# A change to a kernel

A Trainium2 kernel in raw Bass. Each change is traced through the code before it is run; then its result is given, and at the end why.

## The inputs

From the reference program:

~~~python
D_MODEL = 1024
BATCH = 1
SEQ = 256
DEPTH = 1
N_META = 16
D_MIX = D_MODEL
D_HYENA = D_MIX // 2
D_HGRN = D_MIX - D_HYENA
HYENA_ORDER = 2
SHORT_CONV = 3
FILTER_EMB = 33
FILTER_BANDS = (FILTER_EMB - 1) // 2
FILTER_HIDDEN = 64
DECAY_TARGET = 1e-2
FAST_DECAY_PCT = 0.3
SLOW_DECAY_PCT = 1.5
HGRN_HEAD_DIM = 128
HGRN_HEADS = D_HGRN // HGRN_HEAD_DIM
CHUNK = 64
N_GROUPS = 8
EXPERTS_PER_GROUP = 8
N_EXPERTS = N_GROUPS * EXPERTS_PER_GROUP
TOP_K = 2
D_EXPERT = D_MODEL // 2
MOE_BLOCK = 128
D_HYENA_PROJ = (HYENA_ORDER + 1) * D_HYENA
D_HGRN_PROJ = 5 * D_HGRN
D_IN_PROJ = D_HYENA_PROJ + D_HGRN_PROJ
EPS = 1e-6
DEPTH_2 = 2
N_MEM = 256
N_BRANCH = 5
BRANCH_WIDTH = D_MODEL // 2
N_HEADS = 4
HEAD_DIM = BRANCH_WIDTH // N_HEADS
SB_BLOCK = 128
GMLP_BLOCK = 128
GM_GROUPS = 4
CONV_WIDTH = 4
ROPE_BASE = 10000.0
_first_inputs = second_inputs
_narrow_inputs = second_inputs
_drawn_inputs = setup_inputs
def setup_inputs(seed=0):
    out = dict(first_inputs(seed))
    for name, value in second_inputs(seed + 1).items():
        if name != "x":
            out[name + "_2"] = value
    return out
def setup_inputs(seed=0):
    import zlib
    import numpy as np
    out = dict(_drawn_inputs(seed))
    spreads = {}
    factors = {'lb_bwd': 4.615,
     'b_fgate_2': 26.088,
     'hgrn_norm': 3.975,
     'filt_freq': 3.375,
     'hyena_norm': 2.772,
     'norm_ffn': 3.011}
    for name, (base, spread) in spreads.items():
        noise = np.random.default_rng([zlib.crc32(name.encode()), seed]).standard_normal(out[name].shape)
        drawn = base * np.exp(spread * noise) if base else spread * noise
        out[name] = jnp.asarray(drawn.astype(out[name].dtype))
    for name, factor in factors.items():
        out[name] = (out[name] * factor).astype(out[name].dtype)
    return out
~~~

## The kernel

This version passes the check below. Parts that the changes do not touch are left out, as marked.

~~~python
import math
from contextlib import ExitStack
import numpy as np
import concourse.bass as bass
from concourse import mybir
F32 = mybir.dt.float32
I32 = mybir.dt.int32
ALU = mybir.AluOpType
ACT = mybir.ActivationFunctionType
AX = mybir.AxisListType.X
P = 128
D = 1024
KD = D // P
SEQ = 256
META = 16
T = META + SEQ
HALF = D // 2
# ... lines 18 to 27 left out
NE, NG, EPG = 64, 8, 8
CAP = 32
GRP = 4
NGRP = NE // GRP
FE = HALF
LAYERS = 2
NH, HD = 4, 128
# ... lines 35 to 45 left out
WSLOT = 4096
LN_EXP = "natural_log_exp_and_others"
RING = 6
# ... lines 49 to 55 left out
HEAD_SUMS = ((3, 0), (3, 1), (2, 1), (6, 0))
RING2 = 3
SLOT2 = (2, 0, 1)
UNIT_GROUPS = [("gm_v",), ("sb_v",), ("sb_q",), ("sb_k",), ("mem_k",), ("sb_z", "xa_q"), ("mem_v",), ("xa_z",), ("ml_q", "ml_k"),
               ("ml_v",), ("ml_o",), ("ml_z",), ("rt_q", "rt_k"), ("rt_v",), ("gm_u",), ("rt_z", "gm_z")]
MEM_GROUPS = (("mem_k",), ("mem_v",))
ON_TOKENS = ("mem_v", "sb_v", "ml_v", "rt_v", "gm_v")
MERGE_ORDER = (4, 0, 1, 3, 2)
SHARED_W = 28300
class Pack:
    def __init__(self):
        self.parts, self.at, self.n = [], {}, 0
    def add(self, name, a):
        a = np.asarray(a, np.float32)
        full = np.zeros((P, a.shape[1]), np.float32)
        full[: a.shape[0]] = a
        self.at[name] = (self.n, a.shape[1])
        self.parts.append(full)
        self.n += a.shape[1]
    def array(self):
        return np.ascontiguousarray(np.concatenate(self.parts, axis=1))
def tiles_of(a):
    out = np.zeros((3 * P, a.shape[1]), np.float32)
    out[: a.shape[0]] = a
    return out.reshape(3, P, -1).transpose(1, 0, 2).reshape(P, -1)
def shape_constants():
    c = Pack()
    i = np.arange(P)
    c.add("ident", np.eye(P))
    c.add("ones", np.ones((P, P)))
    c.add("before", i[:, None] < i[None, :])
    c.add("notbefore", i[:, None] >= i[None, :])
    c.add("keymask", np.concatenate([i[:, None] < np.arange(SEQ)[None, :], i[:, None] < i[None, :]], axis=1))
    s = np.arange(P)
    t = np.arange(CHH)
    c.add("causal", s[:, None] <= t[None, :])
    c.add("anticausal", s[:, None] >= t[None, :])
    half = HD // 2
    inv = (np.float32(10000.0) ** (-(np.arange(half, dtype=np.float32) / np.float32(half)))).astype(np.float32)
    c.add("inv_freq", np.concatenate([-inv, inv])[:, None])
# ... lines 96 to 101 stand in the diff
    return c
def layer_constants():
    c = Pack()
    i = np.arange(P)
    earlier = np.zeros((P, SEQ))
    earlier[:, :P] = np.where(i[:, None] <= i[None, :], 0.0, -BIG)
    c.add("causal_neg", earlier)
    lg = np.log(1.0 - 2.0 ** (-5.0 - np.arange(NH)))
    weight = np.zeros((P, NH, 3 * P))
    for at, kt, qs in ((0, 0, np.arange(SEQ)), (SEQ, 1, np.arange(P, SEQ))):
        ks = kt * P + i
        age = qs[None, :] - ks[:, None]
        w = np.where((qs // CH)[None, :] >= (ks // CH)[:, None], np.exp(lg[:, None, None] * np.abs(age)[None]) * SCALE, 0.0)
        weight[:, :, at:at + len(qs)] = w.transpose(1, 0, 2)
    c.add("rt_weight", weight.reshape(P, -1))
    return c
def filter_constants():
    c = Pack()
    th = np.pi * (2 * np.arange(NF) + 1) / (2 * T)
    ang = np.arange(T)[:, None] * th[None, :]
    none = np.zeros((T, NFP - NF))
    c.add("cos", tiles_of(np.concatenate([np.cos(ang), none], axis=1)))
    c.add("sin", tiles_of(np.concatenate([np.sin(ang), none], axis=1)))
    icos, isin = np.cos(ang).T / T, np.sin(ang).T / T
    c.add("icos", np.concatenate([icos[0:P], icos[P:2 * P]], axis=1))
    c.add("isin", np.concatenate([isin[0:P], isin[P:2 * P]], axis=1))
    rest = np.zeros((P, T))
    for i, part in enumerate((icos, isin, -icos, isin)):
        rest[32 * i:32 * i + NF - 2 * P] = part[2 * P:]
    c.add("irest", rest)
    return c
def filter_features():
    c = Pack()
    f = np.float32
    pos = np.arange(T, dtype=f)
    t = (pos / f(T - 1)).astype(f)
    bands = np.linspace(1e-4, 15, 16, dtype=f)
    ang = (f(2.0 * math.pi / T) * pos[:, None] * bands[None, :]).astype(f)
# ... lines 140 to 144 left out
def cols(v):
    v = np.asarray(v)
    return v.reshape(-1, P).T
def first_params(a):
# ... lines 149 to 158 left out
    c.add("filt_b1", np.asarray(a["filt_b1"]).T)
    c.add("filt_b2", np.asarray(a["filt_b2"]).T)
    c.add("filt_freq", np.asarray(a["filt_freq"]).T)
    return c
def layer_params(a, l):
# ... lines 164 to 169 left out
    c.add("b_i", np.asarray(a["b_igate_2"][l])[:, None])
    c.add("b_f", np.concatenate([np.zeros(FG, np.float32), np.asarray(a["b_fgate_2"][l])])[:, None])
    return c
class Chain:
    def __init__(self, eng, sem):
        self.eng, self.sem, self.base, self.n = eng, sem, 0, 0
    def tick(self, ins):
        self.n += 1
        ins.then_inc(self.sem, 1)
    def link(self, ins):
        self.tick(ins)
        self.eng.wait_ge(self.sem, self.base + self.n)
    def turn(self, i, per, start):
        self.base, self.n = start + i * per, 0
# ... lines 184 to 201 left out
        last = pe.matmul(out, ones, squares[:, k, :], start=(k == 0), stop=(k == n - 1))
    last.then_inc(done, 1)
def norm_rstd(act, chain, out, total, width, eps, done):
    chain.link(act.activation(out, total, ACT.Ln, bias=eps, scale=1.0 / width))
    act.activation(out, out, ACT.Exp, scale=-0.5).then_inc(done, 1)
def build_program(nc, d, spot):
    with ExitStack() as ctx:
        named = {}
        def sem(name):
            if name not in named:
                named[name] = nc.alloc_semaphore(name)
            return named[name]
        ring = ctx.enter_context(nc.sbuf_tensor("ring", [P, RING, WSLOT], F32))
# ... lines 215 to 217 left out
        ps = ctx.enter_context(nc.psum_tensor("ps", [P, 8, 512], F32))
# ... lines 219 to 221 left out
        param1 = lay.take(sum(w for _, w in spot["first"].values()))
# ... lines 223 to 230 left out
        def C(name, rows=P):
            at, w = spot["shape"][name]
            return const[0:rows, at:at + w]
        def P1(name, i=None, rows=P):
            at, w = spot["first"][name]
            return param1[0:rows, at:at + w] if i is None else param1[0:rows, at + i:at + i + 1]
        ident, ones, eps = C("ident"), C("ones"), C("eps")
# ... lines 238 to 244 left out
        scratch = ring[:, RING - 2:RING, :].rearrange("p a b -> p (a b)")
# ... lines 246 to 249 left out
        assert m2.at <= 2 * WSLOT
# ... lines 251 to 325 left out
        spare = ring[:, RING2:RING, :].rearrange("p a b -> p (a b)")
# ... lines 327 to 351 left out
        assert lw.at <= (RING - RING2) * WSLOT
# ... lines 353 to 359 left out
        assert lw.at <= (RING - RING2) * WSLOT
# ... lines 361 to 382 left out
        def unit_slot(u):
            return ring[:, SLOT2[u % RING2], :]
        def layer_unit(sp, u):
            width = 3072 if any(plan.merge_unit <= u < plan.out_unit for plan in plans) else WSLOT
            sp.dma_start(unit_slot(u)[:, 0:width], d["w_layers"][u, :, 0:width]).then_inc(w3_in[u % RING2], 16)
        def layers_sync(sp):
# ... lines 389 to 392 left out
            for k in range(0, KD, 2):
                sp.wait_ge(sem("x_out"), (LAYERS - 1) * KD + k + 2)
                sp.dma_start(out[:, k:k + 2, :], x_tok[:, k:k + 2, :]).then_inc(sem("out"), 16)
            sp.wait_ge(sem("out"), 16 * KD // 2)
        def layers_pe(pe):
            for plan in plans:
# ... lines 399 to 474 left out
                for hd in range(NH):
# ... lines 476 to 480 left out
                    pe.matmul(bank[:, 0:3 * P], C("notbefore"), sb_sp, start=True, stop=False, skip_group_check=True)
# ... lines 482 to 621 left out
        def layers_act(act):
# ... lines 623 to 625 left out
            for plan in plans:
# ... lines 627 to 629 left out
                def take(name, i, dst, scale=None):
# ... lines 631 to 635 left out
                    ins = act.copy(dst, src) if scale is None else act.mul(dst, src, scale)
                    ins.then_inc(sem(f"job_out{j % 2}"), 1)
# ... lines 638 to 641 left out
                if l == 0:
                    for k in range(KD):
                        act.activation(an[:, k, :], x_tok[:, k, :], ACT.Square, scale=P1("norm_final", k)).then_inc(sem("sq_pre"), 1)
                        act.activation(post_sq[:, k, :], x_tok[:, k, :], ACT.Square).then_inc(sem("sq_last"), 1)
                else:
                    for k in range(KD):
                        act.wait_ge(sem("x_out"), (l - 1) * KD + k + 1)
                        act.mul(x_gain[:, k, :], x_tok[:, k, :], P2(l, "norm_pre", k)).then_inc(sem("x_gain"), 1)
                        act.activation(an[:, k, :], x_tok[:, k, :], ACT.Square).then_inc(sem("sq_pre"), 1)
# ... lines 651 to 657 left out
                norm_rstd(act, lc, rstd[:, 0:SEQ], ps[:, 3, 0:SEQ], D, eps if l else C("eps_squared"), sem("pre_r"))
                if l == 0:
                    norm_rstd(act, lc, esig[:, 0, :], ps[:, 3, SEQ:2 * SEQ], D, eps, sem("final_r"))
# ... lines 661 to 663 left out
                for m in range(2):
                    j = job("gm_v", m)
                    job_done(act, j)
                    ins = act.activation(gm_v[:, m, :], ps[:, bank_of("gm_v", j), :], ACT.Gelu_apprx_tanh, scale=pre_col[:, m:m + 1])
                    ins.then_inc(sem(f"job_out{j % 2}"), 1)
# ... lines 669 to 765 left out
                for half in range(2):
                    act.dma_start(xr(rt_turned)[64 * half:64 * half + 64, :], rt_qk[64 - 64 * half:128 - 64 * half, :]).then_inc(sem("in_turned"), 16)
# ... lines 768 to 797 left out
                norm_rstd(act, lc, rstd[:, 0:SEQ], ps[:, 2, 0:SEQ], D, eps, sem("post_r"))
        def layers_dve(dve):
            vc = Chain(dve, sem("dve_layer_chain"))
            link, tick = vc.link, vc.tick
            link(dve.tensor_scalar(mean_of, ones, 1.0 / P, None, ALU.mult))
            for plan in plans:
# ... lines 804 to 818 left out
                if l == 0:
                    for k in range(KD):
                        dve.tensor_scalar(x_gain[:, k, :], x_tok[:, k, :], P1("norm_final", k), P2(l, "norm_pre", k), ALU.mult, ALU.mult).then_inc(sem("x_gain"), 1)
# ... lines 822 to 826 left out
                for k in range(1, KD):
                    w("sq_pre", KD, k + 1)
                    ins = dve.tensor_tensor(an[:, 0, :], an[:, 0, :], an[:, k, :], ALU.add)
                    if k < KD - 1 or l == 0:
                        link(ins)
                    else:
                        ins.then_inc(sem("pre_sum"), 1)
# ... lines 834 to 838 left out
                link(dve.tensor_scalar(keyneg, C("keymask"), BIG, -BIG, ALU.mult, ALU.add))
# ... lines 840 to 843 left out
                else:
                    dve.wait_ge(sem("final_r"), 1)
                    for k in range(KD):
                        dve.scalar_tensor_tensor(x_tok[:, k, :], x_tok[:, k, :], P1("norm_final", k), esig[:, 0, :], ALU.mult, ALU.mult).then_inc(sem("x_kept"), 1)
# ... lines 848 to 852 left out
                tick(dve.memset(gm_st[:, :, 6:8], 0.0))
                tick(dve.bn_aggr(gm_mv[:, 0, :], gm_st[:, 0, 0:6]))
                dve.bn_aggr(gm_mv[:, 1, :], gm_st[:, 1, 0:6]).then_inc(sem("gm_var"), 1)
                w("in_layer", 32, 32)
                tick(dve.memset(gm_ws[CH:P, :, 0:CH], 0.0))
# ... lines 858 to 860 left out
                link(dve.tensor_tensor(gm_v, gm_v, gm_rows[:, 0, :].unsqueeze(1).to_broadcast([P, 2, HALF]), ALU.mult))
                dve.tensor_tensor(gm_v, gm_v, gm_rows[:, 1, :].unsqueeze(1).to_broadcast([P, 2, HALF]), ALU.add).then_inc(sem("gm_n"), 1)
                w("gm_ps", 1, 1)
                for g in range(4):
                    dve.tensor_tensor(y_all[:, 2, g, :].rearrange("p (n t) -> p n t", n=2), ps[:, 6 + g // 2, (g % 2) * SEQ:(g % 2 + 1) * SEQ].rearrange("p (n t) -> p n t", n=2),
                                      gm_rows[:, 2, g * P:(g + 1) * P].unsqueeze(1).to_broadcast([P, 2, P]), ALU.add).then_inc(sem("gm_mix"), 1)
                def sb_softplus(hd):
                    w("sb_ln", NH, hd + 1)
                    link(dve.scalar_tensor_tensor(sb_sp, sb_z[:, hd % 2, :], 0.0, sb_sp, ALU.max, ALU.add))
                    dve.tensor_tensor(sb_sp, sb_sp, C("keymask"), ALU.mult).then_inc(sem("sb_sp"), 1)
# ... lines 871 to 886 left out
                def xa_max(hd):
                    w("xl_ps", NH, hd + 1)
                    mx = xa_s[:, 2 * hd, 0:2]
                    link(dve.tensor_reduce(mx, ps[:, 2 + hd % 2, :].rearrange("p (s m) -> p s m", s=2), AX, ALU.max))
                    dve.tensor_scalar(mx, mx, -SCALE, None, ALU.mult).then_inc(sem("xa_max"), 1)
                def xa_share(hd):
# ... lines 893 to 896 left out
                    dve.tensor_tensor(p_, p_, sm.unsqueeze(2).to_broadcast([P, 2, SEQ]), ALU.mult).then_inc(sem("xa_p"), 1)
                def convolve(name, hd):
# ... lines 899 to 902 left out
                    for t in range(1, 4):
                        ins = dve.scalar_tensor_tensor(dst, wide[:, i, t:t + SEQ], P2(l, tap, 4 * t + hd), dst, ALU.mult, ALU.add)
                        if i == 7 and t == 3:
                            ins.then_inc(sem("ml_conv"), 1)
                        else:
                            link(ins)
# ... lines 909 to 927 left out
                tick(dve.tensor_tensor(xr(ml_q), xr(ml_q), wide_flat[:, 0:4 * SEQ], ALU.mult))
                link(dve.scalar_tensor_tensor(xr(ml_k), xr(ml_k), SCALE, wide_flat[:, 4 * SEQ:8 * SEQ], ALU.mult, ALU.mult))
                dve.nop().then_inc(sem("ml_qk"), 1)
                def centre_values(name, v, sums, done):
                    for m in range(2):
                        evacuated(dve, job(name, m))
                        heads = v[:, m, :].rearrange("p (h n) -> p h n", h=NH)
                        link(dve.tensor_reduce(sums[:, m, :], heads, AX, ALU.add))
                        dve.scalar_tensor_tensor(heads, sums[:, m, :].unsqueeze(2).to_broadcast([P, NH, HD]), -1.0 / HD, heads, ALU.mult, ALU.add).then_inc(sem(done), 1)
# ... lines 937 to 943 left out
                link(dve.tensor_tensor_scan(g3, C("zeros", 4), g2, 0.0, ALU.add, ALU.add))
                dve.tensor_tensor(g0, g0, g3, ALU.subtract).then_inc(sem("mg_r"), 1)
                w("mg_r", 2, 1)
                link(dve.tensor_tensor_scan(g4, C("zeros", 4), g0, 0.0, ALU.add, ALU.max))
                tick(dve.tensor_scalar(ml_rows[0:4, 0:SEQ], g4, -1.0, None, ALU.mult))
# ... lines 949 to 983 left out
                for i in range(4):
                    t, qk = (v.rearrange("p (h t) -> p h t", t=SEQ)[:, 2 * i:2 * i + 2, :] for v in (xr(rt_turned), rt_qk))
                    tick(dve.tensor_tensor(t, t, rope[:, 0:1, :].to_broadcast([P, 2, SEQ]), ALU.mult))
                    link(dve.tensor_tensor(qk, qk, rope[:, 1:2, :].to_broadcast([P, 2, SEQ]), ALU.mult))
# ... lines 988 to 1028 left out
                for i in range(1, KD):
                    w("post_sq", KD, i + 1)
                    ins = dve.tensor_tensor(post_sq[:, 0, :], post_sq[:, 0, :], post_sq[:, i, :], ALU.add)
                    if i < KD - 1:
                        link(ins)
                    else:
                        ins.then_inc(sem("post_sum"), 1)
                w("post_r", 1, 1)
                for k in range(0, KD, 2):
                    tick(dve.scalar_tensor_tensor(post[:, k, :], post[:, k, :], P2(l, "norm_post", k), rstd[:, 0:SEQ], ALU.mult, ALU.mult))
                    link(dve.scalar_tensor_tensor(post[:, k + 1, :], post[:, k + 1, :], P2(l, "norm_post", k + 1), rstd[:, 0:SEQ], ALU.mult, ALU.mult))
                    for i in (k, k + 1):
                        dve.tensor_tensor(x_tok[:, i, :], x_tok[:, i, :], post[:, i, :], ALU.add).then_inc(sem("x_out"), 1)
# ... lines 1042 to 1049 left out
        m5 = Layout(ring[:, RING - 3, :])
# ... lines 1051 to 1055 left out
        assert m5.at <= WSLOT
# ... lines 1057 to 1064 left out
        xn = e1.take(2, D)
        logits = e1.take(2, NG + NE)
        pick = e1.take(2, NE)
        slot_of = e1.take(2, NE)
        chosen = e1.take(2, NE)
        small = e1.take(24, 16)
        onehot = e1.take(2, P)
        weighted = e1.take(2, P)
        xg = e1.take(KD, P)
        back = e1.take(SEQ)
        gate_e = e1.take(FE)
        mid = e1.take(FE)
        mid_t = e1.take(FE // P, P)
        y_slot = e1.take(D)
        router = Layout(arena, free_at).take(KD, NG + NE)
        assert KD * (NG + NE) <= 3 * NF
        tok_col = rstd[:, SEQ:SEQ + 2]
        assert e1.at == free_at + EXPERT_W, e1.at - free_at
        mem_w_at = SHARED_W - 2 * WSLOT
        assert kept_end <= mem_w_at
        mem_w = [arena[:, mem_w_at + i * WSLOT:mem_w_at + (i + 1) * WSLOT] for i in range(2)]
# ... lines 1086 to 1088 left out
        x_tok = h[:, :, META:T]
# ... lines 1090 to 1097 left out
        def _(sp):
# ... lines 1099 to 1104 left out
            for u, unit in enumerate(UNIT_ORDER):
                if u >= 3:
                    sp.wait_ge(sem("strip"), 4 * (u - 2))
                sp.dma_start(ring[:, SLOT1[u % 3], :], d["w_first"][unit]).then_inc(sem(f"w1_in{u % 3}"), 16)
# ... lines 1109 to 1116 left out
            def expert_unit(v, g, free):
                s = (v + 2) % RING
                sp.wait_ge(sem("unit_free"), free + v + 1)
                src = d["w_experts"][bass.ds(g * 12 + v, 1), :, :].rearrange("a p n -> (a p) n")
                sp.dma_start(ring[:, s, :], src).then_inc(sem(f"w2_in{s}"), 16)
# ... lines 1122 to 1129 left out
            n_rounds = sp.value_load(rounds[0:1, 0:1], min_val=1, max_val=SEQ // CAP)
            with sp.Fori(1, n_rounds * NGRP) as it:
                g = sp.snap(it % NGRP)
                for v in range(12):
                    expert_unit(v, g, it * 12)
            for u in range(RING2):
                sp.wait_ge(sem("unit_free"), n_rounds * (NGRP * 12) + (SLOT2[u] - 2) % RING + 1)
                layer_unit(sp, u)
        @block.tensor
        def _(pe):
            def weights(n):
                if n % 4 == 0:
                    pe.wait_ge(sem(f"w1_in{n // 4 % 3}"), 16 * (n // 12 + 1))
                return ring[:, SLOT1[n // 4 % 3], :].rearrange("p (s k m) -> p s k m", s=4, k=KD)[:, n % 4]
# ... lines 1144 to 1251 left out
            def head_sum(hd):
                bank, half = HEAD_SUMS[hd]
                pe.wait_ge(sem("sq_head"), hd + 1)
                pe.matmul(ps[:, bank, half * SEQ:(half + 1) * SEQ], ones, head_sq[:, hd, :], start=True, stop=True).then_inc(sem("ss_head"), 1)
# ... lines 1256 to 1327 left out
            pe.sem_inc(sem("unit_free"), 4)
# ... lines 1329 to 1331 left out
            def route(c):
                pe.wait_ge(sem("gained"), c + 1)
                for tt in range(2):
                    last = pe.matmul(ps[:, 2, tt * (NG + NE):(tt + 1) * (NG + NE)], an[:, c, tt * P:(tt + 1) * P], router[:, c, :],
                                     start=(c == 0 and tt == 0), stop=(c == KD - 1), skip_group_check=True)
                if c == KD - 1:
                    last.then_inc(sem("logits_ps"), 1)
                for tt in range(2):
                    last = pe.transpose(ps[:, (3, 6, 4, 5)[c // 4 * 2 + tt], c % 4 * P:(c % 4 + 1) * P], an[:, c, tt * P:(tt + 1) * P], ident)
                    if c % 4 == 3:
                        last.then_inc(sem("xn_ps"), 1)
                pe.wait_ge(sem("sq_ffn"), c + 1)
                for tt in range(2):
                    last = pe.matmul(ps[:, 7, tt:tt + 1], out_sq[:, c, tt * P:(tt + 1) * P], ones[:, 0:1],
                                     start=(c == 0 and tt == 0), stop=(c == KD - 1), skip_group_check=True)
                if c == KD - 1:
                    last.then_inc(sem("ss_ffn"), 1)
            for n in range(4, KD):
                if n >= 6:
                    job_evacuated(pe, WOVEN + n - 2)
                for k in range(KD):
                    last = pe.matmul(ps[:, n % 2, 0:SEQ], w_out[n][:, k, :], mixed(k), start=(k == 0), stop=(k == KD - 1))
                last.then_inc(sem("strip"), 1)
                if n == 5:
                    pe.wait_ge(sem("in_router"), 16)
                    pe.wait_ge(sem("rstd_mem"), 1)
                    for c in range(4):
                        route(c)
                if n == 6:
                    route(4)
                if n == 7:
                    for c in range(5, KD):
                        route(c)
                    pe.sem_inc(sem("unit_free"), 2)
            pe.wait_ge(sem("chosen"), 1)
            pe.wait_ge(sem("tok_col"), 1)
            pe.matmul(ps[:, 7, 0:NE], C("before"), chosen[:, 0, :], start=True, stop=True)
            pe.matmul(ps[:, 7, NE:2 * NE], ones, chosen[:, 0, :], start=True, stop=False)
# ... lines 1370 to 1377 stand in the diff
                                         onehot[:, tt, :], start=(tt == 0), stop=(tt == 1))
                last.then_inc(sem("gather_ps"), 1)
# ... lines 1380 to 1388 stand in the diff
                        for e in range(GRP):
                            last = pe.matmul(ps[CAP * e:CAP * (e + 1), v // 4, :], xg[:, (v % 4) * 2 + k, CAP * e:CAP * (e + 1)],
                                             w[:, k, e, :], start=(v % 4 == 0 and k == 0), stop=(v % 4 == 3 and k == 1))
                    last.then_inc(sem("unit_free"), 1)
                    if v == 3 and mem_job is not None:
                        pe.wait_ge(sem("in_mem_w"), 32)
                        pe.wait_ge(sem("mem_t0"), KD)
                        t = mem_w[mem_job // NH].rearrange("p (s k m) -> p s k m", s=4, k=KD)
                        for k in range(KD):
                            if mem_job < NH:
                                last = pe.matmul(ps[:, 6, 0:SEQ], t[:, mem_job, k, :], mem_t0[:, k, :], start=(k == 0), stop=(k == KD - 1))
                            else:
                                m = mem_job - NH
                                last = pe.matmul(ps[:, 6, :], mem_t0[:, k, m * P:(m + 1) * P], t[:, :, k, :], start=(k == 0), stop=(k == KD - 1))
                        last.then_inc(sem("mem_ps"), 1)
                pe.wait_ge(sem("mid"), it + 1)
                if mem_job is not None:
                    pe.wait_ge(sem("mem_kv"), mem_job + 1)
                for c in range(FE // P):
                    last = pe.transpose(ps[:, 6, c * P:(c + 1) * P], mid[:, c * P:(c + 1) * P], ident)
                last.then_inc(sem("mid_ps"), 1)
                pe.wait_ge(sem("mid_t"), it + 1)
# ... lines 1411 to 1427 stand in the diff
            n_rounds = pe.value_load(rounds[0:1, 0:1], min_val=1, max_val=SEQ // CAP)
            with pe.Fori(PEELED, n_rounds * NGRP) as it:
                expert_group(it)
        @block.scalar
        def _(act):
            ac = Chain(act, sem("act_chain"))
            act.preload_act_table_set(LN_EXP)
            act.wait_ge(sem("in_h"), 16)
            norm_squares(act, xr(h), xr(a), sem("sq_mix"))
            act.wait_ge(sem("in_const"), 16)
            act.wait_ge(sem("ss_mix"), 1)
            norm_rstd(act, ac, rstd, ps[:, 3, 0:T], D, eps, sem("rstd_mix"))
            act.wait_ge(sem("hid_arg"), 1)
            act.activation(hid[0:64, :], hid[0:64, :], ACT.Sin).then_inc(sem("hid_act"), 1)
            def log_forget(it):
                hd, bwd, b = it // 2, it % 2, it % 2
                act.activation(f_rel[:, b, :], hg[:, 4 + 4 * bwd + hd, :], ACT.Ln, bias=lb[:, bwd, 0, hd:hd + 1],
                               scale=lb[:, bwd, 1, hd:hd + 1]).then_inc(sem("log_f"), 1)
            def scan_exp(it):
                b = it % 2
                act.wait_ge(sem("cum"), it + 1)
                act.activation(f_q[:, b, :], f_rel[:, b, :], ACT.Exp).then_inc(sem("scan_exp"), 1)
                act.activation(f_kk[:, b, :], f_rel[:, b, :], ACT.Exp, scale=-1.0).then_inc(sem("scan_exp"), 1)
                act.activation(decay[:, b, :], decay[:, b, :], ACT.Exp).then_inc(sem("scan_exp"), 1)
            for n in range(WOVEN + 1):
                j = strip_of(n)
                if j == 1:
                    act.wait_ge(sem("hid_arg"), 2)
                    act.activation(hid[0:64, :], hid[0:64, :], ACT.Sin).then_inc(sem("hid_act"), 1)
                if n == 20:
                    act.wait_ge(sem("strip_out0"), 7)
                    log_forget(0)
                if n == 21:
                    scan_exp(0)
                if n == LEAD:
                    for i in range(10):
                        o, ft, part = i // 5, i % 5 // 2, i % 5 % 2
# ... lines 1465 to 1491 left out
            def head_rstd(hd):
                act.wait_ge(sem("ss_head"), hd + 1)
                bank, half = HEAD_SUMS[hd]
                norm_rstd(act, ac, head_sq[:, hd, :], ps[:, bank, half * SEQ:(half + 1) * SEQ], P, eps, sem("rstd_head"))
# ... lines 1496 to 1547 left out
            norm_rstd(act, ac, hn_mem, ps[:, 7, 0:SEQ], D, eps, sem("rstd_mem"))
            for c in range(KD):
                job_evacuated(act, WOVEN + c)
                act.activation(out_sq[:, c, :], x_tok[:, c, :], ACT.Square).then_inc(sem("sq_ffn"), 1)
            act.wait_ge(sem("ss_ffn"), 1)
            norm_rstd(act, ac, tok_col, ps[:, 7, 0:2], D, eps, sem("tok_col"))
            act.wait_ge(sem("tok_col"), 1)
            for n, bank in enumerate((3, 6, 4, 5)):
                tt, half = n % 2, n // 2
                act.wait_ge(sem("xn_ps"), n + 1)
                act.activation(xn[:, tt, half * 512:(half + 1) * 512], ps[:, bank, :], ACT.Copy, scale=tok_col[:, tt:tt + 1]).then_inc(sem("xn"), 1)
# ... lines 1559 to 1562 left out
            def expert_group(it, mem_job=None):
                act.wait_ge(sem("back_ps"), it + 1)
                act.copy(back, ps[:, 7, 0:SEQ]).then_inc(sem("back"), 1)
                act.wait_ge(sem("unit_free"), it * 12 + 6 + 4)
                act.activation(gate_e, ps[:, 0, :], ACT.Exp, scale=-1.0).then_inc(sem("gate_exp"), 1)
                if mem_job is not None:
                    act.wait_ge(sem("mem_ps"), mem_job + 1)
                    if mem_job < NH:
                        act.copy(mem_k0[:, mem_job, :], ps[:, 6, 0:SEQ]).then_inc(sem("mem_kv"), 1)
                    else:
                        act.copy(mem_v0[:, mem_job - NH, :], ps[:, 6, :]).then_inc(sem("mem_kv"), 1)
                act.wait_ge(sem("mid_ps"), it + 1)
                act.copy(xr(mid_t), ps[:, 6, :]).then_inc(sem("mid_t"), 1)
# ... lines 1576 to 1578 left out
            n_rounds = act.value_load(rounds[0:1, 0:1], min_val=1, max_val=SEQ // CAP)
            with act.Fori(PEELED, n_rounds * NGRP) as it:
                expert_group(it)
        @block.vector
        def _(dve):
            vc = Chain(dve, sem("dve_chain"))
            link, tick = vc.link, vc.tick
# ... lines 1586 to 1637 left out
            link(dve.tensor_scalar(ang, ang, C("inv_freq"), None, ALU.mult))
            for i, turn in ((0, 0.0), (1, 0.25)):
                r = rope[:, i, :]
                link(dve.tensor_scalar(tmp, ang, 0.5 / math.pi, turn, ALU.mult, ALU.add))
# ... lines 1642 to 1645 left out
                link(dve.tensor_scalar(r, r, 2 * math.pi * turn, None, ALU.add))
# ... lines 1647 to 1653 left out
            tick(dve.tensor_scalar(lb[:, :, 1, :], lb[:, :, 0, :], -1.0, 1.0, ALU.mult, ALU.add))
            link(dve.tensor_scalar(lb[:, :, 2, :], lb[:, :, 0, :], -1.0, None, ALU.add))
            dve.wait_ge(sem("filt_ps"), 12)
            def conv_stage(n):
# ... lines 1658 to 1662 left out
                elif k < 4:
# ... lines 1664 to 1678 left out
                    tick(dve.tensor_tensor(yc, uc, kc, ALU.mult))
                    tick(dve.tensor_tensor(t1, us, ks, ALU.mult))
                    tick(dve.tensor_tensor(ys, uc, ks, ALU.mult))
                    link(dve.tensor_tensor(t2, us, kc, ALU.mult))
                    tick(dve.tensor_tensor(yc, yc, t1, ALU.subtract))
# ... lines 1684 to 1704 left out
            def decays(it):
# ... lines 1706 to 1711 left out
                link(dve.tensor_tensor_scan(cum[:, order], C("run"), rel[:, order], 0.0, ALU.mult, ALU.add))
                c3, r3 = cum.rearrange("p (c t) -> p c t", t=CHH), rel.rearrange("p (c t) -> p c t", t=CHH)
                mid_at, end_at = (CHH - 1 - MIDH, 0) if bwd else (MIDH, CHH - 1)
                link(dve.tensor_tensor(r3, c3, c3[:, :, mid_at:mid_at + 1].to_broadcast([P, NCH, CHH]), ALU.subtract))
                from_chunk, to_chunk = (slice(1, NCH), slice(0, NCH - 1)) if bwd else (slice(0, NCH - 1), slice(1, NCH))
                dve.tensor_tensor(decay[:, b, :], r3[:, from_chunk, end_at], c3[:, to_chunk, mid_at], ALU.add).then_inc(sem("cum"), 1)
            def scan_inputs(it):
                hd, bwd, b = it // 2, it % 2, it % 2
                dve.wait_ge(sem("scan_exp"), 3 * it + 3)
                tick(dve.scalar_tensor_tensor(f_q[:, b, :], hg[:, hd, :], lb[:, bwd, 2, hd:hd + 1], f_q[:, b, :], ALU.mult, ALU.mult))
# ... lines 1722 to 1754 left out
            for it in range(2 * NH):
                b = it % 2
                dve.wait_ge(sem("scores_ps"), it + 1)
                mask = C("anticausal" if it % 2 else "causal", CHH).unsqueeze(1).to_broadcast([CHH, NCH, CHH])
# ... lines 1759 to 1770 left out
                for n, i in enumerate(chunks):
                    if n == 0:
                        link(dve.tensor_scalar(st[:, i, :], u[:, i, :], dec[:, i:i + 1], None, ALU.mult))
                    else:
                        link(dve.tensor_tensor(st[:, i, :], st[:, chunks[n - 1], :], u[:, i, :], ALU.add))
                        ins = dve.tensor_scalar(st[:, i, :], st[:, i, :], dec[:, i:i + 1], None, ALU.mult)
                        if n < NCH - 2:
                            link(ins)
                        else:
                            ins.then_inc(sem("state"), 1)
# ... lines 1781 to 1794 left out
            for c in range(KD):
# ... lines 1796 to 1799 left out
                dve.tensor_scalar(an[:, c, :], x_tok[:, c, :], P1("norm_ffn", c), None, ALU.mult).then_inc(sem("gained"), 1)
# ... lines 1801 to 1809 left out
            def bc(v, n):
                return v.to_broadcast([P, 2, n])
            def first_max(values, best, hot, t1):
                link(dve.tensor_reduce(best, values, AX, ALU.max))
                link(dve.tensor_tensor(t1, values, bc(best, 8), ALU.is_ge))
                link(dve.scalar_tensor_tensor(t1, t1, -64.0, eight, ALU.mult, ALU.add))
                link(dve.tensor_reduce(first, t1, AX, ALU.min))
                link(dve.tensor_tensor(hot, t1, bc(first, 8), ALU.is_equal))
            eight = C("eight").unsqueeze(1).to_broadcast([P, 2, 8])
            g_hot, e_sel, e1_hot, e2_hot, t1 = sm(3), sm(4), sm(5), sm(6), sm(8)
            g_max, e1_max, e2_max, second, first, total, top = (sm(i, 1) for i in (0, 1, 9, 7, 10, 11, 3))
            total, w1, w2 = small[:, 22:24, 0:1], small[:, 22:24, 1:2], small[:, 22:24, 2:3]
            dve.wait_ge(sem("logits_ps"), 1)
            link(dve.tensor_copy(xr(logits), ps[:, 2, 0:2 * (NG + NE)]))
            lg, le = logits[:, :, 0:NG], logits[:, :, NG:NG + NE]
            first_max(lg, g_max, g_hot, t1)
            link(dve.tensor_tensor(sm(2), lg, bc(g_max, 8), ALU.subtract))
            link(dve.tensor_tensor(pick.rearrange("p t (g e) -> p t g e", g=NG), le.rearrange("p t (g e) -> p t g e", g=NG),
                                   g_hot.unsqueeze(3).to_broadcast([P, 2, NG, EPG]), ALU.mult))
            for tt in range(2):
                (link if tt else tick)(dve.tensor_reduce(e_sel[:, tt, :], pick[:, tt, :].rearrange("p (g e) -> p e g", g=NG), AX, ALU.add))
            first_max(e_sel, e1_max, e1_hot, t1)
            link(dve.scalar_tensor_tensor(e_sel, e1_hot, -BIG, e_sel, ALU.mult, ALU.add))
            first_max(e_sel, e2_max, e2_hot, t1)
            dve.tensor_tensor(second, e2_max, e1_max, ALU.subtract).then_inc(sem("route_arg"), 1)
            def spread(out, per_expert):
                for tt in range(2):
                    ins = dve.tensor_tensor(out[:, tt, :].rearrange("p (g e) -> p g e", g=NG), g_hot[:, tt, :].unsqueeze(2).to_broadcast([P, NG, EPG]),
                                            per_expert[:, tt, :].unsqueeze(1).to_broadcast([P, NG, EPG]), ALU.mult)
                    (link if tt else tick)(ins)
            link(dve.tensor_tensor(t1, e1_hot, e2_hot, ALU.add))
            spread(chosen, t1)
            dve.nop().then_inc(sem("chosen"), 1)
            dve.wait_ge(sem("route_exp"), 4)
            link(dve.tensor_reduce(total, sm(2), AX, ALU.add))
            link(dve.tensor_scalar(w1, second, 1.0, None, ALU.add))
            link(dve.tensor_tensor(w1, w1, total, ALU.mult))
            link(dve.reciprocal(w1, w1))
            link(dve.tensor_tensor(w2, w1, second, ALU.mult))
            link(dve.tensor_tensor(e1_hot, e1_hot, bc(w1, 8), ALU.mult))
            link(dve.tensor_tensor(e2_hot, e2_hot, bc(w2, 8), ALU.mult))
            link(dve.tensor_tensor(e1_hot, e1_hot, e2_hot, ALU.add))
            spread(pick, e1_hot)
# ... lines 1853 to 1859 stand in the diff
            dve.wait_ge(sem("rounds"), 1)
# ... lines 1861 to 1882 stand in the diff
                    dve.tensor_tensor(gate_e, ps[:, 0, :], gate_e, ALU.mult).then_inc(sem("gated"), 1)
# ... lines 1884 to 1897 stand in the diff
                dve.wait_ge(sem("round_end"), r + 1)
        block_one.close()
        nc.clear_and_free_semaphores(list(named.values()))
        named.clear()
        nc.all_engine_barrier()
        with nc.Block() as block:
            @block.sync
            def _(sp):
                layers_sync(sp)
            @block.tensor
            def _(pe):
                layers_pe(pe)
            @block.scalar
            def _(act):
                layers_act(act)
            @block.vector
            def _(dve):
                layers_dve(dve)
INPUTS = ["const", "fourier", "features", "param1", "filt_w1", "filt_w2", "filt_w3", "h", "w_first", "router",
          "w_experts", "w_mem", "positions", "mem", "w_layers", "param2", "late", "w_if", "gm_ws", "gm_rows"]
def strips(w):
    w = np.asarray(w)
    n = w.shape[1] // P
    return w.reshape(KD, P, n, P).transpose(2, 1, 0, 3).reshape(n, P, KD * P)
def units(s):
    return s.reshape(-1, 4, P, KD * P).transpose(0, 2, 1, 3).reshape(-1, P, WSLOT)
def expert_units(gate, up, down):
# ... lines 1925 to 1931 stand in the diff
    shape, fourier, features, first = shape_constants(), filter_constants(), filter_features(), first_params(a)
    out["const"], out["fourier"], out["features"], out["param1"] = (c.array() for c in (shape, fourier, features, first))
    for n in ("filt_w1", "filt_w2", "filt_w3"):
        out[n] = a[n][0]
    tokens = np.concatenate([a["meta_tokens"], a["x"][0]], axis=0)
    out["h"] = tokens.T.reshape(KD, P, T).transpose(1, 0, 2).reshape(P, KD * T)
    out["w_first"] = np.concatenate([units(strips(a["w_in"][0])), units(strips(a["w_out"][0]))])
    router = np.concatenate([a["w_router_group"][0], a["w_router_expert"][0].reshape(D, NE)], axis=1)
    out["router"] = router.reshape(KD, P, NG + NE).transpose(1, 0, 2).reshape(P, -1)
    out["w_experts"] = expert_units(a["w_gate"][0], a["w_up"][0], a["w_down"][0])
    out["positions"] = a["positions_2"].reshape(SEQ)
    out["mem"] = a["mem_2"][0].T.reshape(KD, P, SEQ).transpose(1, 0, 2).reshape(P, -1)
    params = [layer_params(a, l) for l in range(LAYERS)]
    out["param2"] = np.stack([c.array() for c in params])
    w = HALF
    ml, gates = 4 * w, 9 * w
    gm = gates + 8
    rt, xa, mg = gm + 3 * w, gm + 7 * w, gm + 9 * w
    column = {"xa_q": xa, "xa_z": xa + w}
    column.update({f"sb_{n}": i * w for i, n in enumerate("qkvz")})
    column.update({f"ml_{n}": ml + i * w for i, n in enumerate("qkvoz")})
    column.update({f"gm_{n}": gm + i * w for i, n in enumerate("uvz")})
    column.update({f"rt_{n}": rt + i * w for i, n in enumerate("qkvz")})
    layers, memory = [], []
    for l in range(LAYERS):
        w_in, kv = a["w_in_2"][l], a["w_mem_kv_2"][l]
        parts = []
        for n in (n for group in UNIT_GROUPS for n in group):
            if n in ("mem_k", "mem_v"):
                at = 0 if n == "mem_k" else w
                (parts if l else memory).append(units(strips(kv[:, at:at + w])))
            else:
                parts.append(units(strips(w_in[:, column[n]:column[n] + w])))
        gate = strips(w_in[:, mg:]).reshape(NBR, KD, P, KD * P)
        up = a["w_up_2"][l].reshape(NBR, 4, P, KD, P).transpose(0, 3, 2, 1, 4).reshape(NBR, KD, P, 4 * P)
        pair = np.concatenate([gate, up], axis=3)[list(MERGE_ORDER)].transpose(1, 0, 2, 3).reshape(-1, 2, P, 1536).transpose(0, 2, 1, 3).reshape(-1, P, 3072)
        parts.append(np.concatenate([pair, np.zeros((len(pair), P, WSLOT - 3072), np.float32)], axis=2))
# ... lines 1969 to 1974 left out
    w_if = np.zeros((LAYERS, D, FG + 4), np.float32)
    w_if[:, :, 0:4], w_if[:, :, FG:FG + 4] = a["w_in_2"][:, :, gates:gates + 4], a["w_in_2"][:, :, gates + 4:gates + 8]
    out["w_if"] = w_if.reshape(LAYERS, KD, P, FG + 4).transpose(0, 2, 1, 3).reshape(LAYERS, P, -1)
    out["gm_ws"] = a["gm_ws_2"].transpose(0, 3, 1, 2).reshape(LAYERS, P, -1)
    out["gm_rows"] = np.stack([a["gm_ln_g_2"], a["gm_ln_b_2"], a["gm_bs_2"].reshape(LAYERS, HALF)], axis=1).reshape(LAYERS, -1)
    return out, {"shape": shape.at, "first": first.at, "layer": params[0].at, "late": late.at}
def kernel(**inputs):
    import concourse.bacc as bacc
    from concourse.bass_utils import run_bass_kernel_spmd
    arrays, spot = layout({k: np.asarray(v) for k, v in inputs.items()})
# ... lines 1985 to 1990 left out
    d["out"] = nc.dram_tensor("out", (D, SEQ), F32, kind="ExternalOutput").ap()
    build_program(nc, d, spot)
    r = run_bass_kernel_spmd(nc, [send], core_ids=[0])
    return r.results[0]["out"].T.reshape(1, SEQ, D)
~~~

## The check

Each version is built for the chip and then run in the instruction-level simulator with its race detector on. The run must end, and the outputs must be finite and agree with the reference within bounds. A version can fail by a data race, a semaphore race, a deadlock, NaN or inf, wrong values, a read of memory that it has not written, or a refusal by the build. The simulator fills memory that was never written with NaN and refuses most reads of bytes that still belong to an earlier tile. The race detector takes semaphore waits and drains, with what follows from them, as order. Queue order serves between TensorE's matmuls and transposes, except in the row-tile case below; on another engine it does not order a compute instruction's write after an earlier compute instruction's read, whatever the distance. It also counts as data races, when nothing orders them, two engines on one PSUM bank and 32-partition quadrant, reads included; two matmuls from different row tiles of one tiling mode into one bank and quadrant; and two Pool instructions in which different Q7 cores both read or both write the same 16 partitions, the cores being counted from each operand's start partition. A wait on an engine's compute instruction covers its earlier compute instructions. Most reads of SBUF or PSUM bytes last written under another tensor's name are refused, padding included.

## Change 1, to the kernel above

~~~diff
--- before.py
+++ after.py
@@ -96,6 +96,7 @@
     c.add("run", np.broadcast_to((np.arange(T) % CHH != 0)[None], (P, T)))
     c.add("zeros", np.zeros((4, SEQ)))
     c.add("slots", np.broadcast_to(np.arange(CAP)[None], (P, CAP)))
+    c.add("turn", np.broadcast_to(CAP * (np.arange(NGRP) == NGRP - 1)[None], (P, NGRP)))
     c.add("eight", np.broadcast_to(np.arange(8)[None], (P, 8)))
     c.add("eps", np.full((P, 1), EPS))
     c.add("eps_squared", np.full((P, 1), EPS * EPS))
@@ -1370,8 +1371,16 @@
             pe.matmul(ps[:, 7, NE:2 * NE], C("before"), chosen[:, 1, :], start=False, stop=True)
             pe.matmul(ps[:, 7, 2 * NE:3 * NE], ones, chosen[:, 0, :], start=True, stop=False)
             pe.matmul(ps[:, 7, 2 * NE:3 * NE], ones, chosen[:, 1, :], start=False, stop=True).then_inc(sem("slots_ps"), 1)
+            def scatter(it, q):
+                pe.wait_ge(sem("y_slot"), 4 * it + q + 1)
+                for k in (2 * q, 2 * q + 1):
+                    last = pe.matmul(ps[:, 4 + q, (k % 2) * SEQ:(k % 2 + 1) * SEQ], y_slot[:, k * P:(k + 1) * P], back,
+                                     start=True, stop=True)
+                last.then_inc(sem("scatter_ps"), 1)
             def expert_group(it, mem_job=None):
                 pe.wait_ge(sem("onehot"), it + 1)
+                if mem_job != 0:
+                    pe.wait_ge(sem("scattered"), 4 * it)
                 for k in range(KD):
                     for tt in range(2):
                         last = pe.matmul(ps[:, 4 + k // 4, (k % 4) * P:(k % 4 + 1) * P], xn[:, tt, k * P:(k + 1) * P],
@@ -1380,9 +1389,10 @@
                 for tt in range(2):
                     last = pe.transpose(ps[:, 7, tt * P:(tt + 1) * P], weighted[:, tt, :], ident)
                 last.then_inc(sem("back_ps"), 1)
-                pe.wait_ge(sem("xg"), 2 * it + 2)
                 for v in range(8):
                     s = (v + 2) % RING
+                    if v in (0, 2):
+                        pe.wait_ge(sem("xg"), 2 * it + 1 + v // 2)
                     pe.wait_ge(sem(f"w2_in{s}"), it * 32 + (v // RING + 1) * 16)
                     w = ring[:, s, :].rearrange("p (k e n) -> p k e n", k=2, n=FE)
                     for k in range(2):
@@ -1411,17 +1421,16 @@
                 for v in range(8, 12):
                     s = (v + 2) % RING
                     pe.wait_ge(sem(f"w2_in{s}"), it * 32 + (v // RING + 1) * 16)
-                    w = ring[:, s, :].rearrange("p (e n) -> p e n", n=D)
-                    for half in range(2):
+                    w = ring[:, s, :].rearrange("p (c e n) -> p c e n", c=4, n=SEQ)
+                    q = v - 8
+                    for c in range(4):
                         for e in range(GRP):
-                            last = pe.matmul(ps[CAP * e:CAP * (e + 1), 2 + half, :], mid_t[:, v - 8, CAP * e:CAP * (e + 1)],
-                                             w[:, e, half * 512:(half + 1) * 512], start=(v == 8), stop=(v == 11))
+                            last = pe.matmul(ps[CAP * e:CAP * (e + 1), 2 + q % 2, 0:SEQ], mid_t[:, c, CAP * e:CAP * (e + 1)],
+                                             w[:, c, e, :], start=(c == 0), stop=(c == 3))
                     last.then_inc(sem("unit_free"), 1)
-                pe.wait_ge(sem("y_slot"), 2 * it + 2)
-                for k in range(KD):
-                    last = pe.matmul(ps[:, 4 + k // 2, (k % 2) * SEQ:(k % 2 + 1) * SEQ], y_slot[:, k * P:(k + 1) * P], back,
-                                     start=True, stop=True)
-                last.then_inc(sem("scatter_ps"), 1)
+                    if q >= 1:
+                        scatter(it, q - 1)
+                scatter(it, 3)
             for it in range(PEELED):
                 expert_group(it, it)
             pe.wait_ge(sem("rounds"), 1)
@@ -1853,7 +1862,17 @@
             dve.wait_ge(sem("slots_ps"), 1)
             link(dve.scalar_tensor_tensor(xr(slot_of), ps[:, 7, 0:2 * NE], 1.0, xr(chosen), ALU.add, ALU.mult))
             link(dve.tensor_scalar(xr(slot_of), xr(slot_of), -1.0, None, ALU.add))
-            link(dve.tensor_reduce(first[:, 0, :], ps[:, 7, 2 * NE:3 * NE], AX, ALU.max))
+            slots = C("slots").unsqueeze(1).to_broadcast([P, GRP, CAP])
+            def hot(tt):
+                return onehot[:, tt, :].rearrange("p (e s) -> p e s", e=GRP)
+            def of_group(v, tt, g):
+                return v[:, tt, bass.ds(g * GRP, GRP)].unsqueeze(2).to_broadcast([P, GRP, CAP])
+            tick(dve.tensor_reduce(first[:, 0, :], ps[:, 7, 2 * NE:3 * NE], AX, ALU.max))
+            for tt in range(2):
+                (link if tt else tick)(dve.tensor_tensor(hot(tt), slots, of_group(slot_of, tt, 0), ALU.is_equal))
+            for tt in range(2):
+                ins = dve.tensor_tensor(weighted[:, tt, :].rearrange("p (e s) -> p e s", e=GRP), hot(tt), of_group(pick, tt, 0), ALU.mult)
+            ins.then_inc(sem("onehot"), 1)
             link(dve.tensor_scalar(first[:, 0, :], first[:, 0, :], 1.0 / CAP, 0.5 - 0.5 / CAP, ALU.mult, ALU.add))
             link(dve.tensor_scalar(first[:, 0, :], first[:, 0, :], MAGIC, -MAGIC, ALU.add, ALU.add))
             dve.tensor_copy(rounds[:, 0:1], first[:, 0, :]).then_inc(sem("rounds"), 1)
@@ -1861,22 +1880,21 @@
             n_rounds = dve.value_load(rounds[0:1, 0:1], min_val=1, max_val=SEQ // CAP)
             mc = Chain(dve, sem("expert_chain"))
             per = 4
-            slots = C("slots").unsqueeze(1).to_broadcast([P, GRP, CAP])
             with dve.Fori(0, n_rounds) as r:
                 with dve.Fori(0, NGRP) as g:
                     it = dve.snap(r * NGRP + g)
+                    following = dve.snap((g + 1) % NGRP)
                     mc.turn(it, per, 0)
-                    for tt in range(2):
-                        mc.tick(dve.tensor_tensor(onehot[:, tt, :].rearrange("p (e s) -> p e s", e=GRP), slots,
-                                                  slot_of[:, tt, bass.ds(g * GRP, GRP)].unsqueeze(2).to_broadcast([P, GRP, CAP]), ALU.is_equal))
-                    dve.wait_ge(mc.sem, mc.base + mc.n)
-                    for tt in range(2):
-                        ins = dve.tensor_tensor(weighted[:, tt, :].rearrange("p (e s) -> p e s", e=GRP), onehot[:, tt, :].rearrange("p (e s) -> p e s", e=GRP),
-                                                pick[:, tt, bass.ds(g * GRP, GRP)].unsqueeze(2).to_broadcast([P, GRP, CAP]), ALU.mult)
-                    ins.then_inc(sem("onehot"), 1)
                     dve.wait_ge(sem("gather_ps"), it + 1)
                     for j in range(2):
                         dve.tensor_copy(xr(xg[:, 4 * j:4 * j + 4, :]), ps[:, 4 + j, :]).then_inc(sem("xg"), 1)
+                    for tt in range(2):
+                        mc.tick(dve.scalar_tensor_tensor(hot(tt), slots, C("turn")[:, bass.ds(g, 1)], of_group(slot_of, tt, following), ALU.add, ALU.is_equal))
+                    dve.wait_ge(mc.sem, mc.base + mc.n)
+                    dve.wait_ge(sem("back_ps"), it + 1)
+                    for tt in range(2):
+                        ins = dve.tensor_tensor(weighted[:, tt, :].rearrange("p (e s) -> p e s", e=GRP), hot(tt), of_group(pick, tt, following), ALU.mult)
+                    ins.then_inc(sem("onehot"), 1)
                     dve.wait_ge(sem("gate_exp"), it + 1)
                     mc.link(dve.tensor_scalar(gate_e, gate_e, 1.0, None, ALU.add))
                     mc.link(dve.reciprocal(gate_e, gate_e))
@@ -1884,14 +1902,17 @@
                     dve.wait_ge(sem("gated"), it + 1)
                     dve.wait_ge(sem("unit_free"), it * 12 + 6 + 8)
                     dve.tensor_tensor(mid, gate_e, ps[:, 1, :], ALU.mult).then_inc(sem("mid"), 1)
-                    dve.wait_ge(sem("unit_free"), it * 12 + 6 + 12)
-                    for half in range(2):
-                        dve.tensor_copy(y_slot[:, half * 512:(half + 1) * 512], ps[:, 2 + half, :]).then_inc(sem("y_slot"), 1)
                     dve.wait_ge(sem("back"), it + 1)
-                    dve.wait_ge(sem("scatter_ps"), it + 1)
-                    for k in range(0, KD, 2):
-                        dve.tensor_tensor(x_tok[:, k:k + 2, :], x_tok[:, k:k + 2, :], ps[:, 4 + k // 2, :].rearrange("p (k t) -> p k t", k=2),
+                    def add_quarter(q):
+                        dve.wait_ge(sem("scatter_ps"), it * 4 + q + 1)
+                        dve.tensor_tensor(x_tok[:, 2 * q:2 * q + 2, :], x_tok[:, 2 * q:2 * q + 2, :], ps[:, 4 + q, :].rearrange("p (k t) -> p k t", k=2),
                                           ALU.add).then_inc(sem("scattered"), 1)
+                    for q in range(4):
+                        dve.wait_ge(sem("unit_free"), it * 12 + 6 + 9 + q)
+                        dve.tensor_copy(y_slot[:, q * SEQ:(q + 1) * SEQ], ps[:, 2 + q % 2, 0:SEQ]).then_inc(sem("y_slot"), 1)
+                        if q >= 1:
+                            add_quarter(q - 1)
+                    add_quarter(3)
                     dve.wait_ge(sem("scattered"), it * 4 + 4)
                     mc.end_turn(per)
                 dve.tensor_scalar(xr(slot_of), xr(slot_of), -float(CAP), None, ALU.add).then_inc(sem("round_end"), 1)
@@ -1925,7 +1946,7 @@
     out = np.empty((NGRP, 12, P, WSLOT), np.float32)
     for i, w in enumerate((gate, up)):
         out[:, 4 * i:4 * i + 4] = np.asarray(w).reshape(NGRP, GRP, 4, 2, P, FE).transpose(0, 2, 4, 3, 1, 5).reshape(NGRP, 4, P, WSLOT)
-    out[:, 8:] = np.asarray(down).reshape(NGRP, GRP, 4, P, D).transpose(0, 2, 3, 1, 4).reshape(NGRP, 4, P, WSLOT)
+    out[:, 8:] = np.asarray(down).reshape(NGRP, GRP, 4, P, 4, SEQ).transpose(0, 4, 3, 2, 1, 5).reshape(NGRP, 4, P, WSLOT)
     return out.reshape(NGRP * 12, P, WSLOT)
 def layout(a):
     out = {}
~~~

### Trace

1. The hunks in order.
- `shape_constants`: new const `turn`, 16 columns, value 32 in column 15 only.
- PE `scatter(it, q)`: waits `y_slot` 4*it+q+1, writes bank 4+q, increments `scatter_ps`.
- PE group head: waits `scattered` 4*it except when `mem_job` is 0.
- PE gate and up: the `xg` wait is split over v=0 and v=2.
- PE down: units become column quarters q, written to bank 2+q%2, columns 0:256, with scatters interleaved.
- DVE before the loop: the first `onehot` and `weighted` are made early.
- DVE loop head: the next group's `onehot` and `weighted` follow the `xg` copies; `following` and `turn` are used.
- DVE tail: four `y_slot` copies interleaved with four adds.
- `expert_units`: the down weights are repacked.

2. Constant. `CAP * (np.arange(NGRP) == NGRP - 1)[None]` broadcasts to (128,16), and `C` finds it by name. Const grows by 64 bytes per partition. The layout totals are left out, so no space sum can be formed. `C("turn")` is written by the same const load as `slots`.

3. Down weights. `reshape(NGRP, GRP, 4, P, 4, SEQ).transpose(0, 4, 3, 2, 1, 5)` gives axes (group, q, p, c, e, n). A unit row is 4*4*256 = 4096 = WSLOT, read as `"p (c e n) -> p c e n"`. Unit v=8+q holds output columns q*256 onward for every c. The matmul pairs `mid_t[:, c, ...]` with `w[:, c, e, :]`, so contraction chunk c matches. The result goes to `y_slot[:, q*SEQ:(q+1)*SEQ]`, and scatter q reads k=2q and 2q+1, which is 256q to 256q+255. The values agree.

4. Accumulation flags. For bank 2+q%2, c is the outer loop and e the inner one; each e writes 32 partitions, one quadrant. Does a start at e=1 clear e=0's bits? The Trainium skill's PSUM page puts the cleared region at one bank times the quadrants written, so each e owns its bits. Four c steps follow with start only at c=0. In `scatter`, two single matmuls with start share a bank; the second clears bits but not data, and the first needs no further accumulation.

5. Banks 2 and 3. PE order is q0 (bank 2), q1 (bank 3), scatter 0, q2 (bank 2), scatter 1, q3 (bank 3), scatter 2, scatter 3. Can q2 overwrite bank 2 while DVE still copies q0? Scatter 0 waits `y_slot` 4*it+1, which that copy increments. Before q3, scatter 1 waits 4*it+2, the bank 3 copy. The next group's q0 follows scatter 3's wait for 4*it+4. Both banks are closed.

6. Banks 4 to 7 in the scatter. Bank 4 was read by the `xg` copy j=0 and bank 5 by j=1; PE waited 2*it+1 at v=0 and 2*it+2 at v=2. Bank 6 was read by ACT for `mid_t`, waited before v=8. Bank 7 was read by ACT's `act.copy(back, ...)`. DVE runs `dve.wait_ge(sem("back"), it + 1)` before any `y_slot` copy, so each scatter also has `back` complete.

7. The next group's writes to banks 4 to 7. `onehot` now arrives long before the adds end, so it no longer protects these banks. For it=1, PE waits `scattered` 4, all four adds of it=0. For it=7 it waits 28. In the Fori, `mem_job` is None, `None != 0` is true, and the wait stands. For it=0, banks 3 to 6 were read by ACT into `xn`. DVE's wait for `route_exp` 4 precedes `pick` and thus `onehot`, now as before. The lines between `xn` and `expert_group` on ACT are left out; the increments of `route_exp` are there, and the change removes no wait from that path.

8. First `onehot` before the loop. Bank 7 columns 128:192 are read by the ticked `tensor_reduce`. Could PE's transpose into bank 7 meet that read? The tt=1 compare is linked and covers the ticked reduce, and the `onehot` increment comes after it. `slot_of` and `pick` each end in a link. `weighted` reads `hot(tt)` after the link. `first[:, 0, :]` is read only after the same link. The removed start point lay behind DVE's own `rounds` wait, so no other engine's order was lost.

9. `onehot` counts. After the prologue it is 1, after body 0's increment 2, after body 7's 9. PE at it waits it+1. The final body raises it once more, which nobody waits on, and the prefetched contents go unread.

10. Rewriting `onehot` and `weighted`. The gather of it is PE's reader of `onehot`; DVE waits `gather_ps` it+1 first. DVE's own earlier read of `hot(tt)` also needs order, since its queue does not order a write after a read. The `onehot` increment on the tt=1 multiply goes to PE's wait, then to `gather_ps`, then back to DVE, which covers both multiplies. `weighted` is read by PE's transposes, and `dve.wait_ge(sem("back_ps"), it + 1)` precedes its rewrite.

11. Round edge. At g=15, `following` = 0 and `turn` = 32. The compare is slots + 32 == slot_of, the next round's slots == slot_of - 32. A token in slot 37 in round 0 gives local slot 5, as it should. Absent experts hold a negative value, -1 or below, which never matches. At g=3, `following` = 4 and `turn` is 0. The subtraction from `slot_of` follows the chain wait over both compares, so the write comes after the reads; the next read follows `round_end` r+1.

12. Chain. `per = 4`: two ticks, then the links for the add and the reciprocal make 4. The wait on `mc.base + mc.n` sees 2 above the base, and no later increment can meet it early because it is in the same stream.

13. `xg` split. v=0 and 1 read rows 0 to 3, v=2 and 3 rows 4 to 7; copy j=0 fills 0:4 and j=1 fills 4:8. PE writes bank 0 while DVE reads bank 5: different banks. Bank 0's earlier reads by ACT and DVE precede DVE's `xg` copy of this turn. ACT's rewrite of `gate_e` waits for unit v=3, which is behind both `xg` waits.

14. Other reuse. `y_slot` is rewritten in the next turn after DVE waited `scatter_ps` 4*it+4. `back` is rewritten by ACT after the next `back_ps`, which covers PE's earlier scatters. `x_tok` quarters are disjoint in a turn, and `scattered` 4*it+4 closes the turn.

15. Cycle check with it=0. Unit 8 brings `unit_free` to 15 and DVE copies q0. Unit 9 brings 16 and DVE copies q1, then waits `scatter_ps` 1. PE scatters 0 after `y_slot` 1, then runs unit 10 (17), then scatter 1 after `y_slot` 2. DVE adds 0, copies q2, adds 1. Unit 11 brings 18, and the rest follows. No cycle. At the next head, PE waits `scattered` 4, while DVE waits `gather_ps` 2 only after its adds. The weight DMA wakes on the same `unit_free` order as before.

16. Operand legality. The compare takes a [P,1] scalar `C("turn")[:, bass.ds(g, 1)]` at a register-held offset, and `slot_of` at `following * GRP`, at most 60+4 = 64, inside NE. All inputs are SBUF and start at partition 0. The Trainium skill says only that a pointer scalar is a [P,1] operand; it does not say whether its offset may be held in a register, which leaves a small build risk.

17. Weighing. No fault was found. The riskiest new access is PE's early write to banks 4 to 7 in the next group, closed by `pe.wait_ge(sem("scattered"), 4 * it)`. The residual doubts are the register-offset scalar and the unseen layout asserts for 16 columns. The forecast is a pass.

Verdict before the run: it passes the check (chance of passing: 86 in 100).

### Result

The version passed the check. It also gave the right result on a Trainium2 chip.

## Why change 1 passed

A near version failed with a data race:

~~~text
PsumBankConflict: PSUM bank conflict (core 0): PE WRITE(ps) and the earlier DVE READ(ps) both use PSUM bank 2, partitions 0-31, and nothing orders them: the earlier instruction is DVE instruction #368 and engine PE is only synchronized with DVE instructions through #367.
Prior Instruction I-3703 : DVE TensorCopy wait:S[unit_free]>=R[DVE_tmp_3700] out=[dt.float32@arena_set+13290:[[28300, 128], [1, 256]]] in=[dt.float32@ps_set+1024:[[4096, 128], [1, 256]]]  update:S[y_slot]++1
[cut]
~~~

From that version to this one:

~~~diff
--- before.py
+++ after.py
@@ -1426,5 +1426,5 @@
                     for c in range(4):
                         for e in range(GRP):
-                            last = pe.matmul(ps[CAP * e:CAP * (e + 1), 2 + q // 2, (q % 2) * SEQ:(q % 2 + 1) * SEQ], mid_t[:, c, CAP * e:CAP * (e + 1)],
+                            last = pe.matmul(ps[CAP * e:CAP * (e + 1), 2 + q % 2, 0:SEQ], mid_t[:, c, CAP * e:CAP * (e + 1)],
                                              w[:, c, e, :], start=(c == 0), stop=(c == 3))
                     last.then_inc(sem("unit_free"), 1)
@@ -1910,5 +1910,5 @@
                     for q in range(4):
                         dve.wait_ge(sem("unit_free"), it * 12 + 6 + 9 + q)
-                        dve.tensor_copy(y_slot[:, q * SEQ:(q + 1) * SEQ], ps[:, 2 + q // 2, (q % 2) * SEQ:(q % 2 + 1) * SEQ]).then_inc(sem("y_slot"), 1)
+                        dve.tensor_copy(y_slot[:, q * SEQ:(q + 1) * SEQ], ps[:, 2 + q % 2, 0:SEQ]).then_inc(sem("y_slot"), 1)
                         if q >= 1:
                             add_quarter(q - 1)
~~~

The easiest place to break was the reuse of banks 2 and 3 between down quarters. PE runs quarter 1 before `scatter(it, 0)`, so no `y_slot` wait lies between quarter 0 and quarter 1. DVE may start copying quarter 0 once `unit_free` is raised. The line that keeps this right is `ps[CAP * e:CAP * (e + 1), 2 + q % 2, 0:SEQ]`: quarter 1 goes to bank 3. Quarter 2 returns to bank 2 only after scatter 0 waited `4 * it + 1`, and quarter 3 to bank 3 only after scatter 1 waited `4 * it + 2`.

The near version used `2 + q // 2`, putting quarters 0 and 1 in two halves of bank 2. Its message names a DVE TensorCopy reading `ps_set+1024`, 256 wide, with `y_slot`++. That is bank 2, first half: quarter 0's copy. The PE write is not given by id; partitions 0-31 fit e = 0, likely of quarter 1. Disjoint columns do not help. The rule is in the message and in the skill's PSUM page: two engines conflict per bank and 32-partition quadrant, not per address. The near version on a chip: not run.

The trace in hindsight. The forecast was right. Step 5 decided it: it lists the PE order, asks whether quarter 2 can overwrite bank 2 under quarter 0's copy, and closes with `y_slot` 4*it+1, then 4*it+2 for bank 3. Step 7 leans on left-out lines for the `route_exp` increments; ACT's reads into `xn` are printed. Step 2 left the layout total open and step 16 the [P,1] scalar at a register-held offset; the pass settles that both build, and the chip run gave the right result with them.

To carry over. When matmul output is split into pieces that another engine copies out while PE goes on, check that every PE write to the same PSUM bank and quadrant, even at other columns, is ordered with the copy, for example by PE waiting for the copy before that write; putting adjacent pieces in different banks, as here, leaves that wait for where PE returns to a bank.
